# A change to a kernel

A Trainium2 kernel in Tile for eight cores. Each change is traced through the code before it is run; then its result is given, and at the end why.

## The inputs

From the reference program:

~~~python
D_MODEL = 1024
BATCH = 1
SEQ = 1024
DEPTH = 1
N_HEADS = 16
HEAD_DIM = 64
ATTN_WIDTH = N_HEADS * HEAD_DIM
KV_LATENT = 128
IDX_HEADS = 8
IDX_DIM = 64
TOPK_MAX = 256
Q_BLOCK = 128
RNN_WIDTH = 1024
RNN_BLOCKS = 16
RNN_BLOCK_DIM = RNN_WIDTH // RNN_BLOCKS
CONV_WIDTH = 4
LRU_C = 8.0
NORM_EPS = 1e-6
SPLITS = (ATTN_WIDTH, KV_LATENT, IDX_HEADS * IDX_DIM, IDX_DIM, IDX_HEADS, ATTN_WIDTH, RNN_WIDTH, RNN_WIDTH, 2 * D_MODEL)
IN_WIDTH = sum(SPLITS)
kernel_name = 'hybrid_dsa_rglru_gated_block'
_drawn_inputs = setup_float32
def setup_float32(seed: int = 0) -> dict:
    key = jax.random.key(0)
    ks = jax.random.split(key, 24)
    f32 = jnp.float32
    def nrm(k, shape, scale):
        return jax.random.normal(k, shape, f32) * scale
    u = jax.random.uniform(ks[20], (DEPTH, RNN_WIDTH), f32, minval=0.9, maxval=0.999)
    return {
        'x': jax.random.normal(ks[0], (BATCH, SEQ, D_MODEL), f32),
        'norm_gain': 1.0 + nrm(ks[1], (DEPTH, D_MODEL), 0.01),
        'w_in': nrm(ks[2], (DEPTH, D_MODEL, IN_WIDTH), D_MODEL ** -0.5),
        'b_merge': nrm(ks[3], (DEPTH, 2 * D_MODEL), 0.01),
        'kv_norm_gain': 1.0 + nrm(ks[4], (DEPTH, KV_LATENT), 0.01),
        'w_uk': nrm(ks[5], (DEPTH, N_HEADS, KV_LATENT, HEAD_DIM), KV_LATENT ** -0.5),
        'w_uv': nrm(ks[6], (DEPTH, N_HEADS, KV_LATENT, HEAD_DIM), KV_LATENT ** -0.5),
        'idx_ln_gain': 1.0 + nrm(ks[7], (DEPTH, IDX_DIM), 0.01),
        'idx_ln_bias': nrm(ks[8], (DEPTH, IDX_DIM), 0.01),
        'w_attn_proj': nrm(ks[9], (DEPTH, ATTN_WIDTH, D_MODEL), ATTN_WIDTH ** -0.5),
        'conv_w': nrm(ks[10], (DEPTH, CONV_WIDTH, RNN_WIDTH), CONV_WIDTH ** -0.5),
        'conv_b': nrm(ks[11], (DEPTH, RNN_WIDTH), 0.01),
        'w_rg_a': nrm(ks[12], (DEPTH, RNN_BLOCKS, RNN_BLOCK_DIM, RNN_BLOCK_DIM), RNN_BLOCK_DIM ** -0.5),
        'b_rg_a': nrm(ks[13], (DEPTH, RNN_WIDTH), 0.01),
        'w_rg_x': nrm(ks[14], (DEPTH, RNN_BLOCKS, RNN_BLOCK_DIM, RNN_BLOCK_DIM), RNN_BLOCK_DIM ** -0.5),
        'b_rg_x': nrm(ks[15], (DEPTH, RNN_WIDTH), 0.01),
        'lru_lambda': jnp.log(u) - jnp.log1p(-u),
        'w_rnn_proj': nrm(ks[16], (DEPTH, RNN_WIDTH, D_MODEL), RNN_WIDTH ** -0.5),
        'w_out': nrm(ks[17], (DEPTH, D_MODEL, D_MODEL), D_MODEL ** -0.5),
        'final_norm_gain': 1.0 + nrm(ks[18], (D_MODEL,), 0.01),
    }
def setup_float32(seed=0):
    import zlib
    import numpy as np
    out = dict(_drawn_inputs(seed))
    spreads = {}
    factors = {'norm_gain': 3.038,
     'b_merge': 25.393,
     'kv_norm_gain': 8.0,
     'idx_ln_gain': 4.535,
     'idx_ln_bias': 6.169,
     'conv_b': 8.0,
     'b_rg_a': 64.0,
     'b_rg_x': 64.0,
     'final_norm_gain': 33.701}
    for name, (base, spread) in spreads.items():
        noise = np.random.default_rng([zlib.crc32(name.encode()), seed]).standard_normal(out[name].shape)
        drawn = base * np.exp(spread * noise) if base else spread * noise
        out[name] = __import__('jax').numpy.asarray(drawn.astype(out[name].dtype))
    for name, factor in factors.items():
        out[name] = (out[name] * factor).astype(out[name].dtype)
    return out
def setup_inputs():
    return {k: jnp.asarray(v).astype(jnp.bfloat16) for k, v in setup_float32(0).items()}
~~~

## The kernel

This version passes the check below. Parts that the changes do not touch are left out, as marked.

~~~python
from statistics import NormalDist
import numpy as np
import concourse.bass as bass
import concourse.tile as tile
from concourse import mybir
from concourse.kernels.custom_comms.mesh import (
    tile_mesh_allgather_device,
    tile_mesh_alltoall_device,
)
AF = mybir.ActivationFunctionType
ALU = mybir.AluOpType
AX = mybir.AxisListType
BF = mybir.dt.bfloat16
F32 = mybir.dt.float32
HF = mybir.dt.float16
WSC = 16.0
GROUPS = [list(range(8))]
ALL = ("core_a", "core_b", "hbm")
H = 16
NEG = -1.0e30
# ... lines 21 to 25 left out
def input_shard_spec():
    return {
        "conv_w": (None, None, ALL),
        "conv_b": (None, ALL),
        "w_rg_a": (None, ALL, None, None),
        "b_rg_a": (None, ALL),
        "w_rg_x": (None, ALL, None, None),
# ... lines 33 to 57 stand in the diff
        t = np.where(p < 64, 64 * r + p, 512 + 64 * r + p - 64)
        frac = np.minimum(KMAX / (t + 1.0), 0.99)
        z = np.array([NormalDist().inv_cdf(1.0 - f) for f in frac])
        tv[r, :, 0] = t
# ... lines 62 to 71 stand in the diff
    x = ins["x"][0]
    w_in = ins["w_in"][0].rearrange("(k p) n -> p k n", p=128)
    ctab, tvtab = _constants()
    cdram = nc.inline_tensor(ctab, name="ctab")
    tvdram = nc.inline_tensor(tvtab, name="tvtab")
    from contextlib import ExitStack
    with ExitStack() as es:
        const = es.enter_context(tc.sbuf_pool(name="const", bufs=1))
        wp = es.enter_context(tc.sbuf_pool(name="wp", bufs=1))
        big = es.enter_context(tc.sbuf_pool(name="big", bufs=1))
        wk = es.enter_context(tc.sbuf_pool(name="wk", bufs=2))
        sm = es.enter_context(tc.sbuf_pool(name="sm", bufs=2))
        ps = es.enter_context(tc.psum_pool(name="ps", bufs=2))
        def psA(name):
            return ps.tile([128, 1024], F32, tag="A", bufs=2, name=name)
        def psB(name):
            return ps.tile([128, 512], F32, tag="B", bufs=4, name=name)
        def psT(name, dt=HF):
            return ps.tile([128, 8, 128], dt, tag="B", bufs=4, name=name)
# ... lines 91 to 99 stand in the diff
        for b in range(2):
            nc.sync.dma_start_transpose(out=xT[:, :, 512 * b:512 * b + 512], in_=x[512 * b:512 * b + 512, :])
        xa = []
        for i in range(4):
            t = big.tile([128, 2, 1024], BF, tag=f"p{i}", name=f"xp{i}")
            nc.sync.dma_start(out=t[:], in_=x[256 * i:256 * i + 256, :].rearrange("(a p) n -> p a n", p=128))
            xa += [t[:, 0, :], t[:, 1, :]]
# ... lines 107 to 112 stand in the diff
            t = const.tile([128, n], BF, name=name)
            nc.scalar.dma_start(out=t[:], in_=ap.partition_broadcast(128))
            return t
        lngB = brow("lngB", ins["idx_ln_gain"][0], 64)
        lnbB = brow("lnbB", ins["idx_ln_bias"][0], 64)
        kvB = brow("kvB", ins["kv_norm_gain"][0], 128)
        tv = const.tile([128, 4], F32, name="tv")
        nc.gpsimd.dma_start(out=tv[:], in_=tvdram[bass.ds(pid * 128, 128), :])
        tvec = tv[:, 0:1]
# ... lines 122 to 140 stand in the diff
            nc.scalar.activation(out=out, in_=t[:, :n], func=AF.Exp, scale=-0.5)
        def rms_rows(src, name):
            ss = sm.tile([128, 1], F32, tag="ss", name=name + "ss")
            nc.scalar.activation(out=junk[:], in_=src, func=AF.Square, accum_out=ss[:])
            rs = sm.tile([128, 1], F32, tag="rs", name=name + "rs")
            rsq(rs[:], ss[:], 1, 1.0 / 1024)
            return rs
        cols = const.tile([128, 16], F32, name="cols")
        ppt = ps.tile([128, 8], BF, tag="A", name="ppt")
        nc.tensor.transpose(ppt[:], prow[0:8, :], identb[0:8, 0:8])
# ... lines 151 to 157 left out
        xn_h = big.tile([128, 1024], HF, tag="b0", name="xn_h")
        nc.vector.tensor_copy(xn_h[:], xn_o[:])
        xn_l = big.tile([128, 1024], HF, tag="b1", name="xn_l")
# ... lines 161 to 167 left out
        wkm = sm.tile([128, 8], F32, tag="wkm", name="wkm")
        nc.vector.tensor_reduce(out=wkm[:], in_=wk32[:], axis=AX.X, op=ALU.add)
        nc.vector.tensor_scalar(out=wkm[:], in0=wkm[:], scalar1=-1.0 / 64, scalar2=None, op0=ALU.mult)
        nc.vector.tensor_tensor(out=wk32[:], in0=wk32[:], in1=wkm[:].unsqueeze(2).to_broadcast([128, 8, 64]), op=ALU.add)
        nc.scalar.copy(wkv[:, :, 128:192], wk32[:])
        nc.vector.tensor_tensor(out=wkv[:, :, 192:256], in0=wk32[:], in1=wkv[:, :, 128:192], op=ALU.subtract)
        def own_T(src, name, copy):
            t = const.tile([128, 8, 128], HF, tag=name, name=name)
            pt = ps.tile([128, 8, 128], HF, tag="A", name="pt" + name)
            for k in range(8):
                nc.tensor.transpose(pt[:, k, :], src[:, k * 128:(k + 1) * 128], ident[:])
            copy(t[:], pt[:])
# ... lines 180 to 201 stand in the diff
        ssz = const.tile([128, 8, 3], F32, name="ssz")
# ... lines 203 to 210 stand in the diff
                    i = 4 * b + 2 * j + n
                    for k in range(8):
                        st = xT[:, k, i * 128:(i + 1) * 128]
                        nc.tensor.matmul(pz[:, n, :], st, wkv[:, k, 0:192], start=k == 0, stop=False)
                        nc.tensor.matmul(pz[:, n, 128:192], st, wkv[:, k, 192:256], start=False, stop=k == 7)
                sq = wk.tile([128, 2, 192], F32, tag="rl", name=f"sq{b}{j}")
                nc.scalar.activation(out=sq[:], in_=pz[:], func=AF.Square)
                i0 = 4 * b + 2 * j
# ... lines 219 to 226 stand in the diff
                                    scalar2=WSC * WSC * 1e-12, op0=ALU.mult, op1=ALU.add)
            mz = sm.tile([128, 4, 2], F32, tag="mz", name=f"mz{b}")
            nc.vector.tensor_tensor(out=mz[:, :, 0], in0=ssz[:, sl, 0], in1=ssz[:, sl, 1], op=ALU.add)
            nc.vector.scalar_tensor_tensor(out=mz[:, :, 0], in0=mz[:, :, 0], scalar=1.0 / 128, in1=ez[:],
                                           op0=ALU.mult, op1=ALU.add)
            nc.vector.scalar_tensor_tensor(out=mz[:, :, 1], in0=ssz[:, sl, 2], scalar=1.0 / 64, in1=ez[:],
                                           op0=ALU.mult, op1=ALU.add)
            nc.scalar.activation(out=mz[:], in_=mz[:], func=AF.Ln)
            nc.scalar.activation(out=rck[:, sl, :], in_=mz[:], func=AF.Exp, scale=-0.5)
            k32 = sm.tile([128, 4, 64], F32, tag="k32", name=f"k32{b}")
            for j in range(2):
                for n in range(2):
                    i = 4 * b + 2 * j + n
                    nc.vector.scalar_tensor_tensor(out=k32[:, 2 * j + n, :], in0=pzs[j][:, n, 128:192],
                                                   scalar=rck[:, i, 1:2], in1=lngB[:], op0=ALU.mult, op1=ALU.mult)
            nc.vector.tensor_tensor(out=k32[:], in0=k32[:], in1=lnbB[:].unsqueeze(1).to_broadcast([128, 4, 64]),
                                    op=ALU.add)
            kb = k32[:].unsqueeze(2).to_broadcast([128, 4, 2, 64])
            nc.scalar.copy(kn[:, sl, 0], kb)
            nc.vector.tensor_tensor(out=kn[:, sl, 1], in0=kb, in1=kn[:, sl, 0], op=ALU.subtract)
            ptk = ps.tile([128, 2, 4, 128], HF, tag="A", name=f"ptk{b}")
            for n in range(2):
                for j in range(4):
                    nc.tensor.transpose(ptk[:, n, j, :], kn[:, 4 * b + j, n].rearrange("p a b -> p (a b)"), ident[:])
# ... lines 251 to 257 stand in the diff
                    i = 4 * b + 2 * j + n
                    nc.vector.scalar_tensor_tensor(out=c_nat[:, i, :], in0=pzs[j][:, n, 0:128],
                                                   scalar=rck[:, i, 0:1], in1=kvB[:], op0=ALU.mult, op1=ALU.mult)
            ptc = ps.tile([128, 4, 128], HF, tag="A", name=f"ptc{b}")
            for j in range(4):
                nc.tensor.transpose(ptc[:, j, :], c_nat[:, 4 * b + j, :], ident[:])
            nc.scalar.copy(cT[:, 512 * b:512 * b + 512], ptc[:].rearrange("p a b -> p (a b)"))
        cbias = big.tile([128, 1024], F32, tag="f5", name="cbias")
        sio = big.tile([128, 1024], F32, tag="f1", name="sio")
# ... lines 267 to 271 left out
        nc.gpsimd.tensor_tensor(out=cbias[:], in0=cbias[:], in1=sio[:], op=ALU.add)
        sc = const.tile([128, 1024], F32, name="sc")
        def scores(hf):
            sl = slice(512 * hf, 512 * hf + 512)
            for j in range(8):
                o, m = 64 * (j % 2), j // 2
                pr = psB(f"pr{j}{hf}")
                nc.tensor.matmul(pr[:], qih[o:o + 64, m, :], kT[0][o:o + 64, sl], start=True, stop=False)
                nc.tensor.matmul(pr[:], qih[o:o + 64, m, :], kT[1][o:o + 64, sl], start=False, stop=False)
                nc.tensor.matmul(pr[:], qil[o:o + 64, m, :], kT[0][o:o + 64, sl], start=False, stop=True)
                rl = wk.tile([128, 512], F32, tag="rs", bufs=3, name=f"rl{j}{hf}")
                nc.scalar.activation(out=rl[:], in_=pr[:], func=AF.Relu)
                nc.vector.scalar_tensor_tensor(out=sc[:, sl], in0=rl[:], scalar=wi[:, j:j + 1],
                                               in1=(sc if j else cbias)[:, sl], op0=ALU.mult, op1=ALU.add)
        W = {}
        def wload(name, src):
            t = wp.tile([128, 8, 1024], BF, tag="W", bufs=4, name=name)
            nc.sync.dma_start(out=t[:], in_=src)
            W[name] = t
        wuk = wp.tile([128, 16, 64], BF, name="wuk")
        nc.sync.dma_start(out=wuk[:], in_=ins["w_uk"][0].rearrange("h c d -> c h d"))
        wload("q", w_in[:, :, OFF_Q:OFF_Q + 1024])
        wload("g", w_in[:, :, OFF_G:OFF_G + 1024])
        wuv = wp.tile([128, 16, 64], BF, name="wuv")
        nc.sync.dma_start(out=wuv[:], in_=ins["w_uv"][0].rearrange("h c d -> c h d"))
        wload("m0", w_in[:, :, OFF_M:OFF_M + 1024])
# ... lines 298 to 316 stand in the diff
        nc.gpsimd.memset(onesm[:], 1.0)
        io8 = const.tile([128, 8], F32, name="io8")
        nc.gpsimd.iota(io8[:], pattern=[[1, 8]], base=0, channel_multiplier=0,
# ... lines 320 to 322 left out
        ppt2 = ps.tile([128, 8], BF, tag="A", name="ppt2")
        nc.tensor.transpose(ppt2[:], prow2[0:8, :], identb[0:8, 0:8])
        nc.vector.tensor_copy(cols[:, 8:16], ppt2[:])
        wRs = wp.tile([128, 2, 8, 128], HF, name="wRs")
# ... lines 327 to 335 stand in the diff
        nc.gpsimd.memset(sgn[:, 0:2], 1.0)
        nc.gpsimd.memset(sgn[:, 2:4], -1.0)
        thr = const.tile([128, 4], F32, name="thr")
# ... lines 339 to 344 left out
        nc.vector.bn_stats(out=bst[:], in_=sc[:, 0:256])
# ... lines 346 to 397 left out
        nc.vector.copy_predicated(S[:, 2:3], few[:], zero[:])
        dv = big.tile([128, 1024], F32, tag="f5", name="dv")
        nc.vector.tensor_scalar(out=dv[:], in0=sc[:], scalar1=S[:, 2:3], scalar2=sg_[:, 0:1],
                                op0=ALU.subtract, op1=ALU.mult)
# ... lines 402 to 405 left out
        nc.vector.tensor_scalar(out=E[:, 1:2], in0=E[:, 1:2], scalar1=7.0, scalar2=None, op0=ALU.min)
        nc.vector.scalar_tensor_tensor(out=oh[:], in0=io8[:], scalar=E[:, 1:2], in1=v8[:], op0=ALU.is_equal, op1=ALU.mult)
        tau = const.tile([128, 1], F32, name="tau")
# ... lines 409 to 418 stand in the diff
        sg = late[:, 3072:4096]
        og = late[:, 4096:5120]
        ukT = const.tile([128, 8, 128], HF, name="ukT")
        pt = psT("pt_uk", BF)
        for m in range(8):
            nc.tensor.transpose(pt[:, m, :], wuk[:, 2 * m:2 * m + 2, :].rearrange("p a d -> p (a d)"), identb[:])
        nc.scalar.copy(ukT[:], pt[:])
        qT = const.tile([128, 8, 128], HF, tag="xoTl", name="qT")
        for g in range(2):
            pq = psB(f"pq{g}")
            for m in range(4):
                for k in range(8):
                    nc.tensor.matmul(pq[:, m * 128:(m + 1) * 128],
                                     W["q"][:, k, (4 * g + m) * 128:(4 * g + m + 1) * 128], xoT[:, k, :],
                                     start=k == 0, stop=k == 7)
            nc.scalar.copy(qT[:, 4 * g:4 * g + 4, :].rearrange("p a b -> p (a b)"), pq[:])
        ql = const.tile([128, H, 128], HF, name="ql")
        for g in range(2):
            pq = psA(f"pl{g}")
            for m in range(8):
                h = 8 * g + m
                o = 64 * (h % 2)
                c0 = (m % 2) * 512 + (m // 2) * 128
                nc.tensor.matmul(pq[:, c0:c0 + 128], ukT[o:o + 64, h // 2, :], qT[o:o + 64, h // 2, :],
                                 start=True, stop=True)
            nc.scalar.mul(ql[:, 8 * g:8 * g + 8, :].rearrange("p (a b) t -> p b a t", b=2),
                          pq[:].rearrange("p (b a t) -> p b a t", b=2, a=4), 0.125)
        nsp = const.tile([128, 2], F32, name="nsp")
        ab = sm.tile([128, 1], F32, tag="ab", name="ab")
        nc.scalar.activation(out=ab[:], in_=cols[:, 15:16], func=AF.Abs)
        nc.scalar.activation(out=ab[:], in_=ab[:], func=AF.Exp, scale=-1.0)
        nc.scalar.activation(out=ab[:], in_=ab[:], func=AF.Ln, bias=1.0)
        rl_ = sm.tile([128, 1], F32, tag="rl_", name="rl_")
        nc.vector.tensor_scalar(out=rl_[:], in0=cols[:, 15:16], scalar1=-1.0, scalar2=0.0, op0=ALU.mult, op1=ALU.max)
        nc.vector.tensor_tensor(out=ab[:], in0=ab[:], in1=rl_[:], op=ALU.add)
# ... lines 454 to 457 left out
        dcw = const.tile([128, 4, 128], HF, name="dcw")
        nc.gpsimd.tensor_tensor(out=dcw[:], in0=ident[:].unsqueeze(1).to_broadcast([128, 4, 128]),
# ... lines 460 to 465 left out
        prb = psA("prb")
        for i in range(8):
            nc.tensor.matmul(prb[:, i * 128:(i + 1) * 128], onesm[:], dr[:, i, :], start=True, stop=True)
        rB = big.tile([128, 1024], F32, tag="f3", name="rB")
        nc.scalar.copy(rB[:], prb[:])
        xr = big.tile([128, 1028], HF, tag="p1", name="xr")
        nc.gpsimd.memset(xr[:, 0:4], 0.0)
        gr = big.tile([128, 1024], F32, tag="p2", name="gr")
        for n, dst in enumerate((xr[:, 4:1028], gr[:])):
            pr = psA(f"prx{n}")
            for hf in range(2):
# ... lines 477 to 483 stand in the diff
                nc.tensor.matmul(pc[:, hf * 512:(hf + 1) * 512], dcw[:, n, :],
                                 xr[:, hf * 512 + n + 1:hf * 512 + n + 513], start=n == 0, stop=n == 3)
        nc.scalar.activation(out=xc, in_=pc[:], func=AF.Identity, bias=cols[:, 12:13])
        tr = big.tile([128, 1024], F32, tag="f0", name="tr")
        ti = big.tile([128, 1024], F32, tag="f1", name="ti")
        for n, dst in enumerate((tr, ti)):
            pg = psA(f"prg{n}")
            for hf in range(2):
                nc.tensor.matmul(pg[:, hf * 512:(hf + 1) * 512], rga[:, n, :], xc[:, hf * 512:(hf + 1) * 512],
                                 start=True, stop=True)
            nc.scalar.activation(out=dst[:], in_=pg[:], func=AF.Tanh, scale=0.5, bias=hb[:, n:n + 1])
        av = big.tile([128, 1024], F32, tag="f2", name="av")
# ... lines 496 to 507 left out
        for hf in range(2):
# ... lines 509 to 513 left out
            nc.vector.scalar_tensor_tensor(out=sg[:, hf * 512:(hf + 1) * 512], in0=th[:], scalar=1.0, in1=pg[:],
                                           op0=ALU.add, op1=ALU.mult)
        gm = wp.tile([128, 2048], HF, tag="wkv", name="gm")
        for hf in range(4):
            pg = psB(f"pm{hf}")
            nc.tensor.matmul(pg[:], ones[:], bmB[:, hf * 512:(hf + 1) * 512], start=True, stop=False)
            wm = W["m0"] if hf < 2 else W["m1"]
            for k in range(8):
                nc.tensor.matmul(pg[:], xoT[:, k, :], wm[:, k, (hf % 2) * 512:(hf % 2 + 1) * 512],
                                 start=False, stop=k == 7)
            nc.scalar.activation(out=gm[:, hf * 512:(hf + 1) * 512], in_=pg[:], func=AF.Tanh, scale=0.5)
# ... lines 525 to 530 stand in the diff
        hs = tr
        nc.vector.tensor_tensor_scan(out=hs[:], data0=av[:], data1=ti[:], initial=0.0, op0=ALU.mult, op1=ALU.add)
        hg = big.tile([128, 8, 2, 64], HF, tag="p1", name="hg")
        for hf in range(2):
            nc.gpsimd.tensor_tensor(
                out=hg[:, :, hf, :], in0=hs[:, hf * 512:(hf + 1) * 512].rearrange("p (a b) -> p a b", a=8),
# ... lines 537 to 620 stand in the diff
~~~

## The check

Each version is built for the chip and then run in the instruction-level simulator with its race detector on. The run must end, and the outputs must be finite and agree with the reference within bounds. A version can fail by a data race, a semaphore race, a deadlock, NaN or inf, wrong values, a read of memory that it has not written, or a refusal by the build. The simulator fills memory that was never written with NaN and refuses most reads of bytes that still belong to an earlier tile. Tile gives a tile its slot at its first write; tiles of one tag take their slots in the order in which the code first writes them, while other ready work may be reordered; a deadlock over slots is found when the kernel is built. The race detector takes semaphore waits and drains, with what follows from them, as order. Queue order serves between TensorE's matmuls and transposes, except in the row-tile case below; on another engine it does not order a compute instruction's write after an earlier compute instruction's read, whatever the distance. It also counts as data races, when nothing orders them, two engines on one PSUM bank and 32-partition quadrant, reads included; two matmuls from different row tiles of one tiling mode into one bank and quadrant; and two Pool instructions in which different Q7 cores both read or both write the same 16 partitions, the cores being counted from each operand's start partition. A wait on an engine's compute instruction covers its earlier compute instructions. Most reads of SBUF or PSUM bytes last written under another tensor's name are refused, padding included.

## Change 1, to the kernel above

~~~diff
--- before.py
+++ after.py
@@ -33,25 +33,14 @@
         "b_rg_x": (None, ALL),
         "lru_lambda": (None, ALL),
     }
-def _bf(v):
-    a = np.asarray(v, np.float32)
-    u = a.view(np.uint32).astype(np.uint64)
-    u = (u + 0x7FFF + ((u >> 16) & 1)) & 0xFFFF0000
-    return u.astype(np.uint32).view(np.float32)
 def _constants():
-    slopes = np.exp2(-8.0 * np.arange(1, H + 1, dtype=np.float64) / H).astype(np.float32)
-    hi = _bf(slopes)
-    mid = _bf(slopes - hi)
-    lo = _bf(slopes - hi - mid)
-    s = np.arange(1024)
-    blk, rem = (s // 128 * 128).astype(np.float32), (s % 128).astype(np.float32)
-    aug_l = np.zeros((128, H), np.float32)
-    aug_r = np.zeros((128, 1024), np.float32)
-    for n, part in enumerate((hi, mid, lo)):
-        aug_l[2 * n] = part
-        aug_l[2 * n + 1] = part
-        aug_r[2 * n] = blk
-        aug_r[2 * n + 1] = rem
+    slopes = np.exp2(-8.0 * np.arange(1, H + 1, dtype=np.float64) / H)
+    hi = slopes.astype(np.float16)
+    aug = np.zeros((128, H + 1024), np.float16)
+    for g in range(4):
+        aug[32 * g, :H] = hi
+        aug[32 * g + 1, :H] = (slopes - hi.astype(np.float64)).astype(np.float16)
+        aug[32 * g:32 * g + 2, H:] = np.arange(1024)
     p = np.arange(128)
     tv = np.zeros((8, 128, 4), np.float32)
     for r in range(8):
@@ -62,10 +51,7 @@
         tv[r, :, 1] = z
         tv[r, :, 2] = 1.25 * np.sqrt(2 * np.pi) * np.exp(z * z / 2) / (t + 1.0)
         tv[r, :, 3] = t < KMAX
-    return (
-        np.concatenate([aug_l[:6], aug_r[:6]], axis=1).astype(np.float32),
-        tv.reshape(8 * 128, 4),
-    )
+    return aug, tv.reshape(8 * 128, 4)
 def kernel(tc, ins, outs):
     nc = tc.nc
     pid = nc.partition_id()
@@ -91,9 +77,9 @@
         identf = const.tile([128, 128], F32, name="identf")
         nc.gpsimd.iota(identf[:], pattern=[[1, 128]], base=0, channel_multiplier=-1,
                        allow_small_or_imprecise_dtypes=True)
-        xo = const.tile([128, 1024], BF, name="xo")
-        nc.sync.dma_start(out=xo[0:64, :], in_=x[bass.ds(pid * 64, 64), :])
-        nc.sync.dma_start(out=xo[64:128, :], in_=x[bass.ds(pid * 64 + 512, 64), :])
+        nc.scalar.preload_act_table_set("natural_log_exp_and_others")
+        rga = const.tile([128, 2, 128], BF, name="rga")
+        nc.gpsimd.memset(rga[:], 0.0)
         wA = wp.tile([128, 8, NA], BF, tag="wA", name="wA")
         nc.sync.dma_start(out=wA[:], in_=w_in[:, :, OFF_A:OFF_A + NA])
         xT = big.tile([128, 8, 1024], BF, tag="X16", name="xT")
@@ -107,6 +93,9 @@
         prow = const.tile([16, 128], BF, name="prow")
         prow2 = const.tile([16, 128], BF, name="prow2")
         nc.scalar.dma_start(out=prow[0:8, :], in_=ins["norm_gain"][0].rearrange("(k p) -> k p", p=128))
+        xo = const.tile([128, 1024], BF, name="xo")
+        nc.scalar.dma_start(out=xo[0:64, :], in_=x[bass.ds(pid * 64, 64), :])
+        nc.scalar.dma_start(out=xo[64:128, :], in_=x[bass.ds(pid * 64 + 512, 64), :])
         gB = const.tile([128, 1024], BF, tag="gB", name="gB")
         nc.scalar.dma_start(out=gB[:], in_=ins["norm_gain"][0].partition_broadcast(128))
         def brow(name, ap, n):
@@ -122,19 +111,26 @@
         nc.gpsimd.dma_start(out=prow2[0:4, :], in_=ins["conv_w"][0])
         for n, key in enumerate(("conv_b", "b_rg_a", "b_rg_x", "lru_lambda")):
             nc.gpsimd.dma_start(out=prow2[4 + n:5 + n, :], in_=ins[key][0:1, :])
+        for n, key in enumerate(("w_rg_a", "w_rg_x")):
+            for b in range(2):
+                nc.gpsimd.dma_start(out=rga[64 * b:64 * b + 64, n, 64 * b:64 * b + 64], in_=ins[key][0, b])
+        aug = const.tile([128, H + 1024], HF, name="aug")
+        nc.gpsimd.dma_start(out=aug[:], in_=cdram[:, :])
+        bmB = big.tile([1, 2048], BF, tag="f2", name="bmB")
+        nc.gpsimd.dma_start(out=bmB[:], in_=ins["b_merge"][0:1, :])
         wR = wp.tile([128, 2, 8, 128], BF, name="wR")
         nc.sync.dma_start(out=wR[:, 0], in_=w_in[:, :, bass.ds(pid * 128 + OFF_XR, 128)])
         nc.sync.dma_start(out=wR[:, 1], in_=w_in[:, :, bass.ds(pid * 128 + OFF_GR, 128)])
         identb = const.tile([128, 128], BF, name="identb")
-        nc.vector.tensor_scalar(out=identb[:], in0=identf[:], scalar1=0.0, scalar2=None, op0=ALU.is_equal)
+        with tc.high_priority():
+            nc.vector.tensor_scalar(out=identb[:], in0=identf[:], scalar1=0.0, scalar2=None, op0=ALU.is_equal)
         ident = const.tile([128, 128], HF, name="ident")
-        nc.vector.tensor_scalar(out=ident[:], in0=identf[:], scalar1=0.0, scalar2=None, op0=ALU.is_equal)
+        with tc.high_priority():
+            nc.vector.tensor_scalar(out=ident[:], in0=identf[:], scalar1=0.0, scalar2=None, op0=ALU.is_equal)
         eps = const.tile([128, 2], F32, name="eps")
         nc.vector.memset(eps[:, 0:1], 1e-6)
         nc.vector.memset(eps[:, 1:2], 1e-30)
         junk = big.tile([128, 1024], HF, name="junk")
-        warm = const.tile([128, 1], F32, name="warm")
-        nc.scalar.activation(out=warm[:], in_=eps[:, 0:1], func=AF.Ln)
         def rsq(out, in_, n, scale=1.0):
             t = sm.tile([128, 16], F32, tag="powt", name="powt")
             nc.scalar.activation(out=t[:, :n], in_=in_, func=AF.Ln, scale=scale, bias=eps[:, 0:1])
@@ -180,22 +176,6 @@
             return t
         xoT = own_T(xn_h, "xoT", nc.scalar.copy)
         xoTl = own_T(xn_l, "xoTl", nc.vector.tensor_copy)
-        pq = psA("pqi")
-        for m in range(4):
-            for k in range(8):
-                st = wA[:, k, 128 + m * 128:256 + m * 128]
-                nc.tensor.matmul(pq[:, m * 128:(m + 1) * 128], st, xoT[:, k, :], start=k == 0, stop=False)
-                nc.tensor.matmul(pq[:, m * 128:(m + 1) * 128], st, xoTl[:, k, :], start=False, stop=k == 7)
-        qih = const.tile([128, 4, 128], HF, name="qih")
-        qil = const.tile([128, 4, 128], HF, name="qil")
-        nc.scalar.copy(qih[:].rearrange("p a b -> p (a b)"), pq[:, 0:512])
-        nc.vector.tensor_tensor(out=qil[:].rearrange("p a b -> p (a b)"), in0=pq[:, 0:512],
-                                in1=qih[:].rearrange("p a b -> p (a b)"), op=ALU.subtract)
-        pw = psA("pwi")
-        for k in range(8):
-            nc.tensor.matmul(pw[:, 0:8], xoT[:, k, :], wA[:, k, 704:712], start=k == 0, stop=k == 7)
-        wi = const.tile([128, 8], F32, name="wi")
-        nc.vector.tensor_copy(wi[:], pw[:, 0:8])
         c_nat = const.tile([128, 8, 128], HF, name="c_nat")
         kn = big.tile([128, 8, 2, 2, 64], HF, tag="b2", name="kn")
         ssx = const.tile([128, 8], F32, name="ssx")
@@ -203,8 +183,14 @@
         rck = const.tile([128, 8, 2], F32, name="rck")
         kT = [const.tile([128, 1024], HF, tag=f"kT{n}", name=f"kT{n}") for n in range(2)]
         cT = const.tile([128, 1024], HF, name="cT")
-        def keys(b):
+        def keys_mm(b):
             pzs = []
+            for i in range(4 * b, 4 * b + 4):
+                if i % 2:
+                    nc.vector.scalar_tensor_tensor(out=junk2[:], in0=xa[i], scalar=1.0, in1=xa[i], op0=ALU.mult,
+                                                   op1=ALU.mult, accum_out=ssx[:, i:i + 1])
+                else:
+                    nc.scalar.activation(out=junk[:], in_=xa[i], func=AF.Square, accum_out=ssx[:, i:i + 1])
             for j in range(2):
                 pz = ps.tile([128, 2, 192], F32, tag="B", bufs=4, name=f"pz{b}{j}")
                 for n in range(2):
@@ -219,8 +205,8 @@
                 nc.vector.tensor_reduce(out=ssz[:, i0:i0 + 2, :], in_=sq[:].rearrange("p a (b c) -> p a b c", c=64),
                                         axis=AX.X, op=ALU.add)
                 pzs.append(pz)
-            for i in range(4 * b, 4 * b + 4):
-                nc.scalar.activation(out=junk[:], in_=xa[i], func=AF.Square, accum_out=ssx[:, i:i + 1])
+            return pzs
+        def keys(b, pzs):
             sl = slice(4 * b, 4 * b + 4)
             ez = sm.tile([128, 4], F32, tag="ez", name=f"ez{b}")
             nc.vector.tensor_scalar(out=ez[:], in0=ssx[:, sl], scalar1=WSC * WSC * 1e-6 / 1024,
@@ -251,7 +237,6 @@
             for n in range(2):
                 (nc.scalar.copy if n else nc.vector.tensor_copy)(
                     kT[n][:, 512 * b:512 * b + 512], ptk[:, n].rearrange("p a b -> p (a b)"))
-            return pzs
         def latents(b, pzs):
             for j in range(2):
                 for n in range(2):
@@ -298,19 +283,6 @@
         wload("m1", w_in[:, :, OFF_M + 1024:OFF_M + 2048])
         fgB = const.tile([128, 1024], BF, tag="gB", name="fgB")
         nc.sync.dma_start(out=fgB[:], in_=ins["final_norm_gain"][:].partition_broadcast(128))
-        rga = const.tile([128, 2, 128], BF, name="rga")
-        nc.gpsimd.memset(rga[:], 0.0)
-        for n, key in enumerate(("w_rg_a", "w_rg_x")):
-            for b in range(2):
-                nc.gpsimd.dma_start(out=rga[64 * b:64 * b + 64, n, 64 * b:64 * b + 64], in_=ins[key][0, b])
-        cst = big.tile([6, H + 1024], F32, tag="f0", name="cst")
-        nc.gpsimd.dma_start(out=cst[:], in_=cdram[:, :])
-        bmB = big.tile([1, 2048], BF, tag="f2", name="bmB")
-        nc.gpsimd.dma_start(out=bmB[:], in_=ins["b_merge"][0:1, :])
-        augL = const.tile([6, H], BF, name="augL")
-        nc.gpsimd.tensor_copy(augL[:], cst[0:6, 0:H])
-        augR = const.tile([6, 1024], BF, name="augR")
-        nc.gpsimd.tensor_copy(augR[:], cst[0:6, H:])
         ones = const.tile([1, 128], BF, name="ones")
         nc.gpsimd.memset(ones[:], 1.0)
         onesm = const.tile([128, 128], HF, name="onesm")
@@ -327,9 +299,28 @@
         for n in range(2):
             nc.gpsimd.tensor_tensor(out=wRs[:, n], in0=wR[:, n], in1=cols[:, 0:8].unsqueeze(2).to_broadcast([128, 8, 128]),
                                     op=ALU.mult)
-        pz0 = keys(0)
-        pz1 = keys(1)
+        junk2 = wk.tile([128, 1024], BF, tag="rl", name="junk2")
+        pz0 = keys_mm(0)
+        pq = psA("pqi")
+        for m in range(4):
+            for k in range(8):
+                st = wA[:, k, 128 + m * 128:256 + m * 128]
+                nc.tensor.matmul(pq[:, m * 128:(m + 1) * 128], st, xoT[:, k, :], start=k == 0, stop=False)
+                nc.tensor.matmul(pq[:, m * 128:(m + 1) * 128], st, xoTl[:, k, :], start=False, stop=k == 7)
+        qih = const.tile([128, 4, 128], HF, name="qih")
+        qil = const.tile([128, 4, 128], HF, name="qil")
+        nc.scalar.copy(qih[:].rearrange("p a b -> p (a b)"), pq[:, 0:512])
+        nc.vector.tensor_tensor(out=qil[:].rearrange("p a b -> p (a b)"), in0=pq[:, 0:512],
+                                in1=qih[:].rearrange("p a b -> p (a b)"), op=ALU.subtract)
+        pw = psA("pwi")
+        for k in range(8):
+            nc.tensor.matmul(pw[:, 0:8], xoT[:, k, :], wA[:, k, 704:712], start=k == 0, stop=k == 7)
+        wi = const.tile([128, 8], F32, name="wi")
+        nc.vector.tensor_copy(wi[:], pw[:, 0:8])
+        pz1 = keys_mm(1)
+        keys(0, pz0)
         scores(0)
+        keys(1, pz1)
         S = const.tile([128, 4], F32, name="S")
         M = const.tile([128, 2], F32, name="M")
         sgn = const.tile([128, 4], F32, name="sgn")
@@ -409,10 +400,9 @@
         nc.vector.tensor_reduce(out=tau[:], in_=oh[:], axis=AX.X, op=ALU.add)
         nc.vector.tensor_tensor(out=tau[:], in0=tau[:], in1=sg_[:], op=ALU.mult)
         nc.vector.copy_predicated(tau[:], few[:], lowm[:])
-        mneg = big.tile([128, 1024], F32, tag="p0", name="mneg")
-        nc.vector.tensor_scalar(out=mneg[:], in0=sc[:], scalar1=S[:, 2:3], scalar2=tau[:, 0:1],
+        mk01 = big.tile([128, 1024], HF, tag="b0", name="mk01")
+        nc.vector.tensor_scalar(out=mk01[:], in0=sc[:], scalar1=S[:, 2:3], scalar2=tau[:, 0:1],
                                 op0=ALU.subtract, op1=ALU.is_lt)
-        nc.vector.tensor_scalar(out=mneg[:], in0=mneg[:], scalar1=NEG, scalar2=None, op0=ALU.mult)
         late = wp.tile([128, 8 * NA], HF, tag="wA", name="late")
         olT = late[:, 0:2048].rearrange("p (a b) -> p a b", a=H)
         xc = late[:, 2048:3072]
@@ -477,7 +467,9 @@
                 for k in range(8):
                     nc.tensor.matmul(pr[:, hf * 512:(hf + 1) * 512], wRs[:, n, k, :], xT[:, k, hf * 512:(hf + 1) * 512],
                                      start=k == 0, stop=k == 7)
-            nc.vector.tensor_tensor(out=dst, in0=pr[:], in1=rB[:], op=ALU.mult)
+            ev = big.tile([128, 1024], F32, tag=f"f{n}", name=f"ev{n}")
+            nc.scalar.copy(ev[:], pr[:])
+            nc.gpsimd.tensor_tensor(out=dst, in0=ev[:], in1=rB[:], op=ALU.mult)
         pc = psA("pconv")
         for hf in range(2):
             for n in range(4):
@@ -525,6 +517,7 @@
         wload("ap", ins["w_attn_proj"][0].rearrange("(k p) n -> p k n", p=128))
         wload("rp", ins["w_rnn_proj"][0].rearrange("(k p) n -> p k n", p=128))
         wload("wo", ins["w_out"][0].rearrange("(k p) n -> p k n", p=128))
+        nc.scalar.preload_act_table_set("natural_log_exp_and_others")
         nc.scalar.activation(out=tl[:], in_=tl[:], func=AF.Ln, bias=eps[:, 1:2])
         nc.scalar.activation(out=tl[:], in_=tl[:], func=AF.Exp, scale=0.5)
         nc.gpsimd.tensor_tensor(out=ti[:], in0=ti[:], in1=tl[:], op=ALU.mult)
@@ -537,84 +530,158 @@
                 in1=tg[:, hf * 512:(hf + 1) * 512].rearrange("p (a b) -> p a b", a=8), op=ALU.mult)
         hgo = const.tile([128, 8, 128], HF, tag="kT0", name="hgo")
         tile_mesh_alltoall_device(tc, hgo[:], hg[:].rearrange("p a b c -> p a (b c)"), replica_groups=GROUPS)
-        sums = const.tile([128, H], F32, name="sums")
-        nmax = const.tile([128, H], F32, name="nmax")
-        pT2 = big.tile([128, 2, 8, 4, 128], HF, tag="X16", name="pT2")
-        for g in range(4):
+        sel = const.tile([128, 2, 2, 64], HF, name="sel")
+        nc.gpsimd.tensor_copy(sel[:, 0], ident[:, 0:64].unsqueeze(1).to_broadcast([128, 2, 64]))
+        nc.gpsimd.tensor_copy(sel[:, 1], ident[:, 64:128].unsqueeze(1).to_broadcast([128, 2, 64]))
+        mA = big.tile([128, 512], F32, tag="b1", name="mA")
+        mB = big.tile([128, 1024], F32, tag="p0", name="mB")
+        pm = psB("pmA")
+        nc.tensor.matmul(pm[:], sel[:, 0].rearrange("p a b -> p (a b)"), mk01[:, 0:512], start=True, stop=True)
+        nc.scalar.mul(mA[:], pm[:], NEG)
+        pm = psA("pmB")
+        for hf in range(2):
+            sl = slice(512 * hf, 512 * hf + 512)
+            nc.tensor.matmul(pm[:, sl], sel[:, 1].rearrange("p a b -> p (a b)"), mk01[:, sl], start=True, stop=True)
+        nc.scalar.mul(mB[:], pm[:], NEG)
+        sums = const.tile([128, 4, 2, 2], F32, name="sums")
+        nmax = const.tile([128, 4, 2, 2], F32, name="nmax")
+        rsum = const.tile([128, 4, 4], F32, name="rsum")
+        pT2 = big.tile([128, 2, 12, 2, 128], HF, tag="X16", name="pT2")
+        ogT = const.tile([128, 8, 128], HF, tag="kT1", name="ogT")
+        nlm = [0]
+        def logits(pl, hf, h, col, half, grp):
+            a = 32 * grp
+            nc.tensor.matmul(pl[:, hf * 512:hf * 512 + 512],
+                             aug[a:a + 2, h:h + 2].unsqueeze(2).to_broadcast([2, 2, 64]),
+                             aug[a:a + 2, H + col:H + col + 512], start=True, stop=False)
+        def products(pl, hf, h, col, half):
+            nc.tensor.matmul(pl[:, hf * 512:hf * 512 + 512], ql[:, h:h + 2, 64 * half:64 * half + 64],
+                             cT[:, col:col + 512], start=False, stop=True)
+        def softmax_part(pl, lo_, n, mask, g, half, u, lm, p):
+            nc.vector.tensor_tensor_reduce(out=lm[:, lo_:lo_ + n], in0=pl[:, lo_:lo_ + n], in1=mask, scale=-1.0,
+                                           scalar=3.0e38, op0=ALU.add, op1=ALU.min,
+                                           accum_out=nmax[:, g, half, u:u + 1])
+            nc.scalar.activation(out=p[:, lo_:lo_ + n], in_=lm[:, lo_:lo_ + n], func=AF.Exp, scale=-1.0,
+                                 bias=nmax[:, g, half, u:u + 1], accum_out=sums[:, g, half, u:u + 1])
+        def new_lm(name):
+            nlm[0] += 1
+            return (big.tile([128, 1024], F32, tag=f"f{4 + nlm[0] % 2}", name="lm" + name),
+                    wk.tile([128, 1024], HF, tag="rl", bufs=3, name="p" + name))
+        def attend(g):
             pT = pT2[:, g % 2]
-            for m in range(4):
-                h = 4 * g + m
-                pl = psA(f"lg{h}")
-                for hf in range(2):
-                    sl = slice(hf * 512, (hf + 1) * 512)
-                    nc.tensor.matmul(pl[:, sl], ql[:, h, :], cT[:, sl], start=True, stop=False)
-                    nc.tensor.matmul(pl[:, sl], augL[:, h:h + 1].to_broadcast([6, 128]), augR[:, sl], start=False, stop=True)
-                lm = big.tile([128, 1024], F32, tag=f"f{4 + h % 2}", name=f"lm{h}")
-                nc.vector.tensor_tensor_reduce(out=lm[:], in0=pl[:], in1=mneg[:], scale=-1.0, scalar=3.0e38,
-                                               op0=ALU.add, op1=ALU.min, accum_out=nmax[:, h:h + 1])
-                p = wk.tile([128, 1024], HF, tag="rl", name=f"p{h}")
-                nc.scalar.activation(out=p[:], in_=lm[:], func=AF.Exp, scale=-1.0, bias=nmax[:, h:h + 1],
-                                     accum_out=sums[:, h:h + 1])
-                pt = psT(f"ptp{h}")
+            for n in range(3):
+                pl = psA(f"lg{g}{n}")
+                lm, p = new_lm(f"{g}{n}")
+                r = 2 * (n % 2)
+                if n == 0:
+                    for u in range(2):
+                        logits(pl, u, 4 * g + 2 * u, 0, 0, r + u)
+                    for u in range(2):
+                        products(pl, u, 4 * g + 2 * u, 0, 0)
+                    for u in range(2):
+                        softmax_part(pl, 512 * u, 512, mA[:], g, 0, u, lm, p)
+                else:
+                    h = 4 * g + 2 * (n - 1)
+                    for hf in range(2):
+                        logits(pl, hf, h, 512 * hf, 1, r + hf)
+                    for hf in range(2):
+                        products(pl, hf, h, 512 * hf, 1)
+                    softmax_part(pl, 0, 1024, mB[:], g, 1, n - 1, lm, p)
+                pt = psT(f"ptp{g}{n}")
                 for b in range(8):
                     nc.tensor.transpose(pt[:, b, :], p[:, b * 128:(b + 1) * 128], ident[:])
-                if h % 4 == 3:
-                    nc.scalar.copy(pT[:, :, m, :], pt[:])
+                if n == 0:
+                    dst, src = pT[:, 0:4], pt[:].rearrange("p (u b) t -> p b u t", u=2)
                 else:
-                    nc.vector.tensor_copy(pT[:, :, m, :], pt[:])
+                    dst, src = pT[:, 4:12, n - 1], pt[:]
+                if n == 1:
+                    nc.scalar.copy(dst, src)
+                else:
+                    nc.vector.tensor_copy(dst, src)
             po = psB(f"po{g}")
+            for b in range(4):
+                nc.tensor.matmul(po[:, 0:256], c_nat[:, b, :], pT[:, b].rearrange("p a b -> p (a b)"),
+                                 start=b == 0, stop=b == 3)
             for b in range(8):
-                nc.tensor.matmul(po[:], c_nat[:, b, :], pT[:, b].rearrange("p a b -> p (a b)"),
+                nc.tensor.matmul(po[:, 256:512], c_nat[:, b, :], pT[:, 4 + b].rearrange("p a b -> p (a b)"),
                                  start=b == 0, stop=b == 7)
-            nc.scalar.copy(olT[:, 4 * g:4 * g + 4, :].rearrange("p a b -> p (a b)"), po[:])
-        rsum = const.tile([128, H], F32, name="rsum")
-        nc.vector.reciprocal(rsum[:], sums[:])
-        sgr = big.tile([128, 1024], F32, tag="f0", name="sgr")
-        nc.vector.scalar_tensor_tensor(
-            out=sgr[:].rearrange("p (h d) -> p h d", h=H), in0=sg.rearrange("p (h d) -> p h d", h=H), scalar=0.5,
-            in1=rsum[:].unsqueeze(2).to_broadcast([128, H, 64]), op0=ALU.mult, op1=ALU.mult)
-        pov = psA("pov")
-        for h in range(H):
-            nc.tensor.matmul(pov[:, h * 64:(h + 1) * 64], olT[:, h, :], wuv[:, h, :], start=True, stop=True)
-        nc.vector.tensor_tensor(out=og, in0=pov[:], in1=sgr[:], op=ALU.mult)
-        pt = psT("pt_og")
+            nc.scalar.copy(olT[:, 4 * g:4 * g + 4, :].rearrange("p h (a t) -> p a h t", a=2),
+                           po[:].rearrange("p (a h t) -> p a h t", a=2, h=4))
+            pr = ps.tile([128, 2, 2], F32, tag="B", bufs=4, name=f"prs{g}")
+            for half in range(2):
+                for h2 in range(2):
+                    nc.tensor.matmul(pr[64 * half:64 * half + 64, :, h2], identf[:, 64 * h2:64 * h2 + 64],
+                                     sums[:, g, half, :], start=True, stop=True)
+            nc.vector.reciprocal(rsum[:, g], pr[:].rearrange("p a b -> p (a b)"))
+            sl = slice(256 * g, 256 * g + 256)
+            sgr = sm.tile([128, 4, 64], F32, tag="k32", name=f"sgr{g}")
+            nc.gpsimd.tensor_tensor(out=sgr[:], in0=sg[:, sl].rearrange("p (h d) -> p h d", h=4),
+                                    in1=rsum[:, g].unsqueeze(2).to_broadcast([128, 4, 64]), op=ALU.mult)
+            pov = ps.tile([128, 256], F32, tag="B", bufs=4, name=f"pov{g}")
+            for m in range(4):
+                nc.tensor.matmul(pov[:, m * 64:m * 64 + 64], olT[:, 4 * g + m, :], wuv[:, 4 * g + m, :],
+                                 start=True, stop=True)
+            nc.vector.tensor_tensor(out=og[:, sl], in0=pov[:], in1=sgr[:].rearrange("p h d -> p (h d)"), op=ALU.mult)
+            pt = ps.tile([128, 2, 128], HF, tag="B", bufs=4, name=f"pto{g}")
+            for m in range(2):
+                nc.tensor.transpose(pt[:, m, :], og[:, 256 * g + 128 * m:256 * g + 128 * m + 128], ident[:])
+            nc.vector.tensor_copy(ogT[:, 2 * g:2 * g + 2, :], pt[:])
+        for g in range(3):
+            attend(g)
+        yr = big.tile([128, 1024], F32, tag="f1", name="yr")
+        py = psA("pyr")
         for k in range(8):
-            nc.tensor.transpose(pt[:, k, :], og[:, k * 128:(k + 1) * 128], ident[:])
-        ogT = big.tile([128, 8, 128], HF, tag="b1", name="ogT")
-        nc.vector.tensor_copy(ogT[:], pt[:])
+            for hf in range(2):
+                nc.tensor.matmul(py[:, hf * 512:(hf + 1) * 512], hgo[:, k, :], W["rp"][:, k, hf * 512:(hf + 1) * 512],
+                                 start=k == 0, stop=k == 7)
+        nc.vector.scalar_tensor_tensor(out=yr[:], in0=gm[:, 1024:2048], scalar=1.0, in1=py[:], op0=ALU.add, op1=ALU.mult)
+        attend(3)
+        py = psA("pya")
+        for k in range(8):
+            for hf in range(2):
+                nc.tensor.matmul(py[:, hf * 512:(hf + 1) * 512], ogT[:, k, :], W["ap"][:, k, hf * 512:(hf + 1) * 512],
+                                 start=k == 0, stop=k == 7)
+        ya = big.tile([128, 1024], F32, tag="f2", name="ya")
         mixed = big.tile([128, 1024], HF, tag="b0", name="mixed")
-        for n, (src, wn) in enumerate(((hgo, "rp"), (ogT, "ap"))):
-            py = psA(f"py{n}")
+        mxT = big.tile([128, 8, 128], HF, tag="b1", name="mxT")
+        for hf in range(2):
+            sl = slice(512 * hf, 512 * hf + 512)
+            nc.vector.scalar_tensor_tensor(out=ya[:, sl], in0=gm[:, sl], scalar=1.0, in1=py[:, sl],
+                                           op0=ALU.add, op1=ALU.mult)
+            nc.vector.scalar_tensor_tensor(out=mixed[:, sl], in0=yr[:, sl], scalar=0.5, in1=ya[:, sl],
+                                           op0=ALU.mult, op1=ALU.add)
+            pt = ps.tile([128, 4, 128], HF, tag="B", bufs=4, name=f"ptm{hf}")
+            for k in range(4):
+                nc.tensor.transpose(pt[:, k, :], mixed[:, 512 * hf + k * 128:512 * hf + (k + 1) * 128], ident[:])
+            nc.scalar.copy(mxT[:, 4 * hf:4 * hf + 4, :], pt[:])
+        pf = psA("pf")
+        for k in range(8):
             for hf in range(2):
-                for k in range(8):
-                    nc.tensor.matmul(py[:, hf * 512:(hf + 1) * 512], src[:, k, :], W[wn][:, k, hf * 512:(hf + 1) * 512],
-                                     start=k == 0, stop=k == 7)
-            gsl = gm[:, 1024:2048] if n == 0 else gm[:, 0:1024]
-            if n == 0:
-                yr = big.tile([128, 1024], F32, tag="f1", name="yr")
-                nc.vector.scalar_tensor_tensor(out=yr[:], in0=gsl, scalar=1.0, in1=py[:], op0=ALU.add, op1=ALU.mult)
-            else:
-                ya = big.tile([128, 1024], F32, tag="f2", name="ya")
-                nc.vector.scalar_tensor_tensor(out=ya[:], in0=gsl, scalar=1.0, in1=py[:], op0=ALU.add, op1=ALU.mult)
-                nc.vector.scalar_tensor_tensor(out=mixed[:], in0=yr[:], scalar=0.25, in1=ya[:], op0=ALU.mult, op1=ALU.add)
-        pt = psT("pt_mx")
-        for k in range(8):
-            nc.tensor.transpose(pt[:, k, :], mixed[:, k * 128:(k + 1) * 128], ident[:])
-        mxT = big.tile([128, 8, 128], HF, tag="b1", name="mxT")
-        nc.vector.tensor_copy(mxT[:], pt[:])
-        pf = psA("pf")
-        for hf in range(2):
-            for k in range(8):
                 nc.tensor.matmul(pf[:, hf * 512:(hf + 1) * 512], mxT[:, k, :], W["wo"][:, k, hf * 512:(hf + 1) * 512],
                                  start=k == 0, stop=k == 7)
         xf = big.tile([128, 1024], F32, tag="f3", name="xf")
-        nc.vector.scalar_tensor_tensor(out=xf[:], in0=pf[:], scalar=0.5, in1=xo[:], op0=ALU.mult, op1=ALU.add)
-        rf = rms_rows(xf[:], "f")
-        yo = big.tile([128, 1024], BF, tag="b0", name="yo")
-        nc.vector.scalar_tensor_tensor(out=yo[:], in0=xf[:], scalar=rf[:, 0:1], in1=fgB[:],
-                                       op0=ALU.mult, op1=ALU.mult)
-        every = wp.tile([128, 8, 1024], BF, tag="W", bufs=4, name="every")
-        tile_mesh_allgather_device(tc, every[:], yo[:], "R p f -> S p R f", replica_groups=GROUPS)
+        ssf = const.tile([128, 3], F32, name="ssf")
+        for hf in range(2):
+            sl = slice(512 * hf, 512 * hf + 512)
+            nc.vector.scalar_tensor_tensor(out=xf[:, sl], in0=pf[:, sl], scalar=0.25, in1=xo[:, sl],
+                                           op0=ALU.mult, op1=ALU.add)
+            nc.scalar.activation(out=junk[:, sl], in_=xf[:, sl], func=AF.Square, accum_out=ssf[:, hf:hf + 1])
+        nc.vector.tensor_tensor(out=ssf[:, 2:3], in0=ssf[:, 0:1], in1=ssf[:, 1:2], op=ALU.add)
+        rf = const.tile([128, 1], F32, name="rf")
+        rsq(rf[:], ssf[:, 2:3], 1, 1.0 / 1024)
+        yo = big.tile([128, 2, 512], BF, tag="b0", name="yo")
+        every = [wp.tile([128, 8, 512], BF, tag="W", bufs=4, name=f"every{hf}") for hf in range(2)]
+        for hf in range(2):
+            sl = slice(512 * hf, 512 * hf + 512)
+            nc.vector.scalar_tensor_tensor(out=yo[:, hf], in0=xf[:, sl], scalar=rf[:, 0:1], in1=fgB[:, sl],
+                                           op0=ALU.mult, op1=ALU.mult)
+        with tc.collective(replica_groups=GROUPS, shared_outs=[e[:] for e in every], sems=2) as cc:
+            for hf in range(2):
+                cc.remote_dma_broadcast_einops(every[hf][:], yo[:, hf], remote_sem=cc.sems[hf],
+                                               repeat="R p f -> S p R f")
+            for hf in range(2):
+                cc.wait_inc(cc.sems[hf], 16, acquire=[every[hf][:]])
         ov = outs[0][0].rearrange("(h r p) n -> h p r n", h=2, r=8)
-        nc.sync.dma_start(out=ov[0], in_=every[0:64])
-        nc.sync.dma_start(out=ov[1], in_=every[64:128])
+        for hf in range(2):
+            for half in range(2):
+                nc.sync.dma_start(out=ov[half][:, :, 512 * hf:512 * hf + 512], in_=every[hf][64 * half:64 * half + 64])
~~~

### Trace

1. The hunks, in the diff's order.
 - `_constants`: six-row fp32 slope factors become `aug`, fp16 [128, 1040], with rows 32g and 32g+1 filled.
 - Const head: `xo` moves to the scalar queue, `rga` moves up, an activation-table preload is added.
 - `aug` and `bmB` (big, tag `f2`) load early; `identb` and `ident` are built under high priority; `warm` goes.
 - `pqi`/`pwi` move after `keys_mm(0)`; `keys` splits into `keys_mm(b)` and `keys(b, pzs)`; `junk2` (wk, tag `rl`) is new.
 - `mneg` becomes `mk01` (tag `b0`, fp16 0/1).
 - `ev0`, `ev1` (tags `f0`, `f1`) evacuate `prx`; Pool multiplies.
 - Attention is rewritten: `sel`, `mA` (b1), `mB` (p0), `sums`/`nmax` [128,4,2,2], `rsum` [128,4,4], `pT2` [128,2,12,2,128] (X16), `ogT` (const kT1), and `prs`, `pov`, `pto` in PSUM tag B.
 - The tail works by halves; the gather becomes two broadcasts with two semaphores.

2. The slope term. Rows 32g hold `hi`, rows 32g+1 the fp16 remainder, both against `np.arange(1024)`. Integers up to 1023 are exact in fp16. The smallest slope is 2^-8; the largest remainder error is about 2^-25, times 1023 about 3e-5. Harmless. `aug[a:a+2, h:h+2]` broadcast to [2,2,64] gives output partition 64·h2 + t, the order that `ql[:, h:h + 2, 64 * half:64 * half + 64]` gives.

3. Do row tiles collide in a bank? For n = 0, r = 0: bank 0 gets group 0 and bank 1 group 1. For n = 1, r = 2: groups 2 and 3 go to the other A slot. For n = 2, groups 0 and 1 return to the first slot. Inside one tile each bank sees one 32-row tile and then K = 128 `products`, which is another tiling mode. When a slot passes from groups 0/1 to 2/3 (g = 1), the DVE reads in `softmax_part` stand between, and the new tile waits for their release. TensorE starts at 0/32/64/96 are the positions the Trainium skill's TensorE page lists. No conflict.

4. PSUM tag B around the split. `pz00, pz01, pz10, pz11` take all four slots before `scores(0)` asks for `pr00`. The passing order also held four there, but that alone proves nothing. Release of `pz00` needs the square, the `k32` read and the `latents` read into `c_nat`; the last two need `rck[:, 0:4]`, which `keys(0, pz0)` makes before `scores(0)`. None needs a `pr` tile. The `latents` call stands in left-out lines; its DVE reads can be ready work ahead of it. No printed cycle.

5. `junk2` and `sq` share tag `rl` with two slots. `junk2` lives until i = 7; its writes need only `xa[i]`, so `sq` tiles pass through the other slot or wait for writes that do not depend on them. Later `p` asks for `bufs=3` on that tag, where `sq` and `junk2` leave the default 2. Whether the builder objects is not shown.

6. `bmB` now claims `f2` before the left-out lines of `xn_o` and `wk32`. If one of them carries `f2`, it would wait on the late `pm` matmuls. Their tags are not printed, so nothing is concluded.

7. Masks. `sel[:, 0]` repeats `ident[:, 0:64]`, so `pmA[64*h2 + t] = mk01[t, 0:512]`. Rows p < 64 have t = 64r + p below 512, so dropping columns 512 and up loses only non-causal keys. `sel[:, 1]` takes rows 64..127 with all 1024 columns. Times `NEG`, the old `mneg` is reproduced. `mk01` follows `xn_h` in b0.

8. Probabilities. For n = 0, blocks (u b) go to `pT[:, 0:4]` as b, u, t; `po[:, 0:256]` has columns (u, h2, t), that is (head, t). `po[:, 256:512]` is half 1. The copy `"p h (a t) -> p a h t"` matches. The second accumulation group starts after the first has stopped, so clearing the bank's bits loses nothing.

9. The row sums. `sums[:, g, half, u]` holds at partition 64·h2 + t the sum of head 4g + 2u + h2. `rsum` is wanted at partition 64·half + t. The move is
 `nc.tensor.matmul(pr[64 * half:64 * half + 64, :, h2], identf[:, 64 * h2:64 * h2 + 64], sums[:, g, half, :], ...)`.
 As a selection this needs `identf[p, c] = 1` at p = c and 0 elsewhere. Who writes `identf`? The only printed writer is
 `nc.gpsimd.iota(identf[:], pattern=[[1, 128]], base=0, channel_multiplier=-1, ...)`,
 which gives c − p. The identities are other tiles: `out=identb[:], in0=identf[:], ... op0=ALU.is_equal` and the same for `ident`. Neither writes `identf`.

10. Running it: half = 0, u = 0, h2 = 0, t = 0, c = 0: the result is Σ −p·s[p], and the wanted term p = 0 has weight 0. With every sum near 10 this is −81280 instead of 10. For h2 = 0, t = 63, c = 63: Σ(63 − p)·10 = −640. For h2 = 1, t = 63, c = 127: +81280. So `nc.vector.reciprocal(rsum[:, g], ...)` holds factors of wrong size and often wrong sign. It stays finite unless a weighted sum lands on zero, which no printed value suggests.

11. Is the error damped away? `sgr = sg·rsum`, `og = pov·sgr`, and `ogT` feeds `pya`, `ya`, `mixed`, `pf`. Most attention outputs shrink by tens to thousands or flip, so the attention branch is lost from the merge. Every core and group does it. The output would show that.

12. Could a left-out line turn `identf` into an identity? The lines from its iota to `ident` are all printed and have no such write. The remaining left-out lines cannot be read; no printed line of the before version needs `identf` as an identity.

13. Scales in the tail: the 0.5 leaves `sgr`, so `og` doubles; `mixed` uses 0.5·yr + ya, twice the old 0.25·yr + ya; `xf` uses 0.25 instead of 0.5. Consistent.

14. The gather: `every[hf]` is 8 KiB in a 16 KiB `W` slot; `ov[half][:, :, 512*hf:...]` takes [64, 8, 512], which matches. Each half has its own semaphore, with a wait of 16. How much eight senders add is the collective helper's matter and is not shown.

15. Weighing: the possible build objection (`rl` bufs) and the `f2` order rest on unseen facts. The `identf` operand is wrong on every schedule and raises no ordering or space fault, so the run should end with finite outputs whose attention branch is wrong. The forecast is wrong values, the remaining doubt being a left-out rewrite of `identf`.

Verdict before the run: it gives wrong values (chance of passing: 14 in 100).

### Result

The version was refused by the build.

~~~text
AssertionError: In a pool, same tags must have the same bufs, align_bytes and offset, but bufs 3 != 2 or align_bytes 32 != 32 or offset None != None for rl
~~~

## Trying a fix

Step 5: `p` asks for 3 buffers of `rl`; `sq` and `junk2` take `wk`'s default, 2. Tag `rs` already has `bufs=3` and equal 2048-byte tiles, so `p` belongs there. Steps 9 and 10 show a hidden fault, `identf` holding c − p; a float32 copy of `ident` cures it.

~~~diff
--- before.py
+++ after.py
@@ -534,4 +534,6 @@
         nc.gpsimd.tensor_copy(sel[:, 0], ident[:, 0:64].unsqueeze(1).to_broadcast([128, 2, 64]))
         nc.gpsimd.tensor_copy(sel[:, 1], ident[:, 64:128].unsqueeze(1).to_broadcast([128, 2, 64]))
+        idsum = const.tile([128, 128], F32, name="idsum")
+        nc.gpsimd.tensor_copy(idsum[:], ident[:])
         mA = big.tile([128, 512], F32, tag="b1", name="mA")
         mB = big.tile([128, 1024], F32, tag="p0", name="mB")
@@ -567,5 +569,5 @@
             nlm[0] += 1
             return (big.tile([128, 1024], F32, tag=f"f{4 + nlm[0] % 2}", name="lm" + name),
-                    wk.tile([128, 1024], HF, tag="rl", bufs=3, name="p" + name))
+                    wk.tile([128, 1024], HF, tag="rs", bufs=3, name="p" + name))
         def attend(g):
             pT = pT2[:, g % 2]
@@ -611,5 +613,5 @@
             for half in range(2):
                 for h2 in range(2):
-                    nc.tensor.matmul(pr[64 * half:64 * half + 64, :, h2], identf[:, 64 * h2:64 * h2 + 64],
+                    nc.tensor.matmul(pr[64 * half:64 * half + 64, :, h2], idsum[:, 64 * h2:64 * h2 + 64],
                                      sums[:, g, half, :], start=True, stop=True)
             nc.vector.reciprocal(rsum[:, g], pr[:].rearrange("p a b -> p (a b)"))
~~~

The printed `rl` tiles now all have two buffers and the printed `rs` tiles three, so the assertion closes and the tag sizes stay as they were. `idsum` adds 512 bytes per partition and makes the sum matmul a true selection. A tile on `f2` in a left-out line could still deadlock behind the early `bmB`, and the rewritten collective has not yet been built, so a hidden second fault remains quite possible. Chance of passing: 56 in 100.

The patched version was refused by the build.

~~~text
AssertionError: matmul: the stationary operand (lhsT) lowers to [[1040, 2], [1, 2], [0, 64]], which must be a [K, M] pattern with exactly one free dimension (got 3 dims including the partition dim); slice or rearrange lhsT so its free dims merge (the compiler back end: "RHS AP can only have one free dimension")
~~~

### A second try, on top of the first

The first try's buffer fault is gone; the build now reaches a fault that it hid, and the row sums remain untested. The message's [[1040, 2], [1, 2], [0, 64]] is `aug[a:a + 2, h:h + 2]` broadcast in `logits`: row step 1040, two partitions, then two heads and a repeat of 64, steps 1 and 0, which cannot merge. `products` slips likewise: `ql[:, h:h + 2, 64 * half:64 * half + 64]` has head step 128 over runs of 64. Each stationary operand needs 128 evenly stepped columns. `augS` writes the repeats out in `b2`, where `kn` held 4096 bytes per partition and 2048 suffice. Storing `ql` as half, head, row makes a pair contiguous at the same size. Splitting the matmuls would add further column tiles instead.

~~~diff
--- before.py
+++ after.py
@@ -423,5 +423,5 @@
                                      start=k == 0, stop=k == 7)
             nc.scalar.copy(qT[:, 4 * g:4 * g + 4, :].rearrange("p a b -> p (a b)"), pq[:])
-        ql = const.tile([128, H, 128], HF, name="ql")
+        ql = const.tile([128, 2, H, 64], HF, name="ql")
         for g in range(2):
             pq = psA(f"pl{g}")
@@ -432,6 +432,8 @@
                 nc.tensor.matmul(pq[:, c0:c0 + 128], ukT[o:o + 64, h // 2, :], qT[o:o + 64, h // 2, :],
                                  start=True, stop=True)
-            nc.scalar.mul(ql[:, 8 * g:8 * g + 8, :].rearrange("p (a b) t -> p b a t", b=2),
-                          pq[:].rearrange("p (b a t) -> p b a t", b=2, a=4), 0.125)
+            pq4 = pq[:].rearrange("p (b a t) -> p b a t", b=2, a=4)
+            for half in range(2):
+                nc.scalar.mul(ql[:, half, 8 * g:8 * g + 8, :].rearrange("p (a b) t -> p b a t", b=2),
+                              pq4[:, :, :, 64 * half:64 * half + 64], 0.125)
         nsp = const.tile([128, 2], F32, name="nsp")
         ab = sm.tile([128, 1], F32, tag="ab", name="ab")
@@ -536,4 +538,6 @@
         idsum = const.tile([128, 128], F32, name="idsum")
         nc.gpsimd.tensor_copy(idsum[:], ident[:])
+        augS = big.tile([128, H, 64], HF, tag="b2", name="augS")
+        nc.gpsimd.tensor_copy(augS[:], aug[:, 0:H].unsqueeze(2).to_broadcast([128, H, 64]))
         mA = big.tile([128, 512], F32, tag="b1", name="mA")
         mB = big.tile([128, 1024], F32, tag="p0", name="mB")
@@ -555,8 +559,8 @@
             a = 32 * grp
             nc.tensor.matmul(pl[:, hf * 512:hf * 512 + 512],
-                             aug[a:a + 2, h:h + 2].unsqueeze(2).to_broadcast([2, 2, 64]),
+                             augS[a:a + 2, h:h + 2, :].rearrange("p a b -> p (a b)"),
                              aug[a:a + 2, H + col:H + col + 512], start=True, stop=False)
         def products(pl, hf, h, col, half):
-            nc.tensor.matmul(pl[:, hf * 512:hf * 512 + 512], ql[:, h:h + 2, 64 * half:64 * half + 64],
+            nc.tensor.matmul(pl[:, hf * 512:hf * 512 + 512], ql[:, half, h:h + 2, :].rearrange("p a t -> p (a t)"),
                              cT[:, col:col + 512], start=False, stop=True)
         def softmax_part(pl, lo_, n, mask, g, half, u, lm, p):
~~~

Both stationary operands become one free dimension of 128 contiguous elements, in the same order of head and row. `augS` comes after `kn` and `dr` in `b2`, whose readers end before attention, and is no larger; `ql` keeps its size. The values are unchanged. What remains open is what the build had not reached: the broadcasts with two semaphores, the space total, and slot order around the early `bmB`. These keep the chance moderate. Chance of passing: 60 in 100.

The patched version passed the check.

The run confirms that the patched version builds and agrees with the reference; it was not run on a chip. The patch cures both refusals and keeps the change's parts, with three buffers for `p`, now shared with the score tiles on tag `rs`. The first try's words that the printed `rs` tiles all have three buffers hold for the pool `wk` only: the pool `sm` has a tag `rs` of its own with the default of two, and the rule counts each pool alone. `augS` has to wait for the last reads of `dr`. No run tested the `idsum` or the `ql` hunk alone.

## Why change 1 failed

Within one pool, all tiles of a tag must give the same bufs, and a missing count is the pool's default; the first message states the rule. Before the change `p` carried no count either, which protected `sq`. The second rule is TensorE's: the stationary operand may have one free dimension. The old `augL[:, h:h+1].to_broadcast([6, 128])` and `ql[:, h, :]` each had just one. A refused build yields no program.

The trace in hindsight. Step 5 reached the place and let it go with "Whether the builder objects is not shown"; step 15 then set it aside as resting on unseen facts. That assumed a tag can carry two slot counts. Two counts could not describe one set of shared slots, and the printed code hints at the rule: every printed tag `B` tile repeats `bufs=4`, and every printed `W` tile does too, including the new `every` tiles. The build comes before any value is computed, so this ranked above steps 9 to 11.

Step 2 passed the second refusal by. It compared the order of the output partitions of `aug[a:a+2, h:h+2]` and `ql[:, h:h + 2, 64 * half:64 * half + 64]`, and did not ask whether their two free dimensions merge into one.

Steps 9 and 10 hold on the printed lines: `identf` holds c − p when the `prs` matmuls use it, and the sums −81280, −640 and +81280 recount correctly for the assumed rows. The patched version reads `idsum` there, a float32 copy of `ident`. The effect of `identf` in the failing version was never run.

To carry over. When a change adds a tile to a tag, or alters a tile's tag or `bufs`, compare the count with every other tile of that tag in the same pool, reading the pool's default where no count is written. The message asks the same of `align_bytes` and `offset`. For each new stationary operand, check also that its free dimensions merge into one. Either fault is met while building, before any wrong value.
